# A change to a kernel

A Trainium2 kernel in raw Bass. Each change is traced through the code before it is run; then its result is given, and at the end why.

## The inputs

From the reference program:

~~~python
D_MODEL = 1024
BATCH = 1
SEQ = 512
DEPTH = 2
POOL_GROUPS = 4
POOL_WINDOWS = (2, 4, 8, 16)
POOL_WIDTH = 3 * D_MODEL // 8
POOL_GROUP_DIM = POOL_WIDTH // POOL_GROUPS
CONV_WIDTH = 3 * D_MODEL // 8
HEAD_DIM = 64
DIL_CONFIGS = ((128, 1), (512, 4), (2048, 16))
HEADS_PER_GROUP = 4
ATTN_HEADS = HEADS_PER_GROUP * len(DIL_CONFIGS)
ATTN_WIDTH = ATTN_HEADS * HEAD_DIM
ATTN_OUT_WIDTH = HEADS_PER_GROUP * HEAD_DIM
ROT_DIM = HEAD_DIM // 4
ROPE_THETA = 500000.0
QUERY_BLOCK = 128
N_BRANCHES = 3
IN_SPLITS = (POOL_WIDTH, CONV_WIDTH, CONV_WIDTH, CONV_WIDTH, ATTN_WIDTH, ATTN_WIDTH, ATTN_WIDTH, N_BRANCHES * D_MODEL)
IN_WIDTH = POOL_WIDTH + 3 * CONV_WIDTH + 3 * ATTN_WIDTH + N_BRANCHES * D_MODEL
MEM_LEN = 256
MEM_HEADS = 4
MEM_HEAD_DIM = D_MODEL // 8
MEM_WIDTH = MEM_HEADS * MEM_HEAD_DIM
D_FF = ((8 * D_MODEL // 3 + 127) // 128) * 128
CONV_K = 3
RMS_EPS = 1e-6
GRID_W = 64
CTX_LEN = 256
ROPE_THETA_2 = 10000.0
ROPE_FREQS = HEAD_DIM // 4
A_HEADS = 8
def setup_inputs(seed=0):
    out = dict(first_inputs(seed))
    for name, value in second_inputs(seed + 1).items():
        if name != "x":
            out[name + "_2"] = value
    return out
def setup_inputs(seed=0):
    import zlib
    import numpy as np
    out = dict(_drawn_inputs(seed))
    spreads = {}
    factors = {'b_mod_2': 2.853,
     'norm_g_2': 4.641,
     'qk_norm_a_2': 8.0,
     'diff_lambda_2': 5.485,
     'diff_subln_2': 8.0,
     'sink_c_2': 8.0,
     'rpb_d_2': 8.0}
    for name, (base, spread) in spreads.items():
        noise = np.random.default_rng([zlib.crc32(name.encode()), seed]).standard_normal(out[name].shape)
        drawn = base * np.exp(spread * noise) if base else spread * noise
        out[name] = __import__('jax').numpy.asarray(drawn.astype(out[name].dtype))
    for name, factor in factors.items():
        out[name] = (out[name] * factor).astype(out[name].dtype)
    return out
~~~

## The kernel

This version passes the check below. Parts that the changes do not touch are left out, as marked.

~~~python
from contextlib import ExitStack, contextmanager
import concourse.bass as bass
from concourse import mybir
ALU = mybir.AluOpType
ACT = mybir.ActivationFunctionType
AX = mybir.AxisListType
F32 = mybir.dt.float32
F32R = mybir.dt.float32r
I32 = mybir.dt.int32
P = 128
DEPTH = 2
D = 1024
KB = D // P
T = 512
TC = 256
TA = T + TC
# ... lines 17 to 51 left out
STAGED_AT = 13
LAG = 4
RAW_SLOTS = 4
SLOTS = 2
# ... lines 56 to 59 left out
    def at(self, name, more=0):
        return self.n[name] + more + self.var[name]
    def add(self, name, k=1):
# ... lines 63 to 75 left out
def build(nc, stream, modw, crow, x, mem, params1, positions, consts, poolw, masks, ctx, params2, small2, rope2, band, rpb, out):
    with ExitStack() as stack:
        def sem(name):
            return stack.enter_context(nc.semaphore(name))
        top = [0]
        def place(name, shape, dt=F32, at=None):
            size = 1
            for s in shape[1:]:
                size *= s
            if at is None:
                at = top[0]
                top[0] += -(-size // 8) * 8
            return nc.alloc_sbuf_tensor_at(name, shape, dt, offset=base0 + 4 * at)
# ... lines 89 to 92 left out
        IDENT = place("IDENT", [P, P])
# ... lines 94 to 98 left out
        DEN = place("DEN", [P, 4])
        MX = place("MX", [P, 8])
# ... lines 101 to 135 left out
        PB = place("PB", [P, 2, TA], at=S0)
# ... lines 137 to 180 left out
        LM = place2("LM", [P, 8])
# ... lines 182 to 186 left out
        U2 = place2("U2", [P, IN2, TA])
# ... lines 188 to 202 left out
        PTH = place("PTH", [P, 2, 6, 2, P], F32R, at=S0 + 2 * TA)
        hi4, lo4 = at_u2 - 12 * TA, at_u2 - 4 * TA
        u4, tail = at_u2 + 4 * TA, at_u2 + IN2 * TA
        PS = stack.enter_context(nc.psum_tensor("PS", [P, 8, T], F32))
        FLAT = PS[:].rearrange("p b n -> p (b n)")
        U2R = place("U2R", [P, IN2, TA], F32R, at=at_u2)
        FIRST = dict(ptl=place("PTL_1", [P, 2, 6, 2, P], F32R, at=hi4), kh=place("KH_1", [P, TA], F32R, at=at2[0] - TA),
                     vh=place("VH_1", [P, TA], F32R, at=lo4 + 3 * TA))
        SECOND = dict(ptl=place("PTL_2", [P, 2, 6, 2, P], F32R, at=at_u2))
        FULL_PAIRS, FULL_QB = 2 * 24, 6
        FULL_P = ((PB[:, 0, :], PB[:, 1, :]), tuple(place(f"FULL_P{h}", [P, TA], at=tail + (3 + h) * TA)[:] for h in range(2)))
        FULL_O = place("FULL_O", [P, 2, P], at=tail + 5 * TA)
        FULL_DIAG = place("FULL_DIAG", [P, 2, 2, P], at=tail + 5 * TA + 2 * P)
        assert tail + 6 * TA <= at2[0] - TA
        FULL_NORM = place("FULL_NORM", [P, 2, P], at=at_mr)
        def kept_at(name, places):
            homes = {at: place(f"{name}{j}", [P, TA], F32R, at=at)[:] for j, at in enumerate(dict.fromkeys(places))}
            return tuple(homes[at] for at in places)
        spare, last_home = tail + 6 * TA, at2[0] - TA
# ... lines 222 to 228 stand in the diff
        def plain(k):
            return k < 24
        def all_keys(k):
            return k % FULL_QB < 4
        class Turned:
            def __init__(self, k, at, parts, par, blocks, slots):
                self.k, self.at, self.parts, self.par, self.blocks, self.slots = k, at, parts, par, blocks, slots
                self.n = (blocks[1] - blocks[0]) * (slots[1] - slots[0]) * P
                self.banks = list(dict.fromkeys(p[0] for p in parts))
            def into(self, tile):
                return tile[:, self.par, self.blocks[0]:self.blocks[1], self.slots[0]:self.slots[1], :]
            def source(self):
                shape = FLAT[:, self.at:self.at + self.n]
                return shape.rearrange("p (b q n) -> p b q n", q=self.slots[1] - self.slots[0], n=P)
        def turned_of(k):
            par = k % 2
            if plain(k):
                units = []
                if all_keys(k):
                    for h in range(2):
                        at = (4 + 2 * h) * T
                        units.append(Turned(k, at, [(4 + 2 * h, at + b * P, h, b * P, None) for b in range(4)], par, (0, 4), (h, h + 1)))
                c0 = T if all_keys(k) else 0
                units.append(Turned(k, 5 * T, [(5, 5 * T + (2 * b + h) * P, h, c0 + b * P, None) for b in range(2) for h in range(2)], par, (4, 6), (0, 2)))
                return units
            i = k - 24
            if not all_keys(k):
                at, order = (4 + 2 * par) * T, range(2)
            elif par == 0:
# ... lines 258 to 264 stand in the diff
        PTF = place("PTF", [P, 2, 6, 2, P], at=S0 + 2 * TA)
        def by_scalar(u):
            return not plain(u.k) or u.slots[1] - u.slots[0] == 1
        def by_vector(u):
            return not plain(u.k) or u.slots[1] - u.slots[0] == 2
        def scalar_count(n):
            return sum(by_scalar(u) for u in TURNED[:n + 1])
        def vector_count(n):
# ... lines 273 to 287 stand in the diff
        PAIRS = 2 * 16
        PAIR_P = ((PB[:, 0, :], PB[:, 1, :]), tuple(place(f"PAIR_P{h}", [P, TA], at=Z + h * TA)[:] for h in range(2)))
        DIAG = place("DIAG", [P, 2, P], at=at_mr)
        GRID_BIAS = ((BIAS[:, 0, :], BIAS[:, 1, :]),
                     (place("GRID1_0", [P, BW], at=at_band)[:], place("GRID1_1", [P, BW], at=at_u2 + 4 * TA)[:]))
        def in_band(j):
            return j < 4
        PAIR_QH = tuple(place(f"PAIR_QH{j}", [P, TA if j else T], F32R, at=at)[:] for j, at in enumerate(
            (Z + 2 * TA, lo4 + TA, lo4, lo4 + TA, tail, at_u2 - 5 * TA - 4 * TA, tail, at_u2 + 6 * TA)))
        PAIR_KH = (FIRST["kh"][:],) * 4 + tuple(place(f"PAIR_KH{j}", [P, TA], F32R, at=at)[:] for j, at in enumerate(
            (tail + TA, at_u2 - TA, tail + TA, at_u2 + 10 * TA)))
        PAIR_VH = (FIRST["vh"][:],) * 4 + tuple(place(f"PAIR_VH{j}", [P, TA], F32R, at=at)[:] for j, at in enumerate(
            (tail + 2 * TA, at2[0] - TA, tail + 2 * TA, at2[0] - TA)))
# ... lines 301 to 315 left out
        landed = [sem(f"landed{s}") for s in range(RAW_SLOTS)]
        high_split, split_ready, units_done = sem("high_split"), sem("split_ready"), sem("units_done")
        x_in = sem("x_in")
        taken = [sem("taken0"), sem("taken1")]
        consts_in, mem_in, pool_in, stored = sem("consts_in"), sem("mem_in"), sem("pool_in"), sem("stored")
        passed = sem("passed")
        tables_ready, sin_ready, ang_ready = sem("tables_ready"), sem("sin_ready"), sem("ang_ready")
        x_ready, sq_ready, sq_taken = sem("x_ready"), sem("sq_ready"), sem("sq_taken")
        stat_done, root_ready = sem("stat_done"), sem("root_ready")
        val_ready, hi_ready, lo_ready = sem("val_ready"), sem("hi_ready"), sem("lo_ready")
        pooled, pool_mixed = sem("pooled"), sem("pool_mixed")
        vt_done, vt_ready, roped = sem("vt_done"), sem("vt_ready"), sem("roped")
        s_done, max_ready, exp_done = sem("s_done"), sem("max_ready"), sem("exp_done")
        pt_done, pts_ready, o_done, o_taken, ot_done = sem("pt_done"), sem("pts_ready"), sem("o_done"), sem("o_taken"), sem("ot_done")
        mem_ready, layer_ready = sem("mem_ready"), sem("layer_ready")
        merge_done, gate_taken, ab_taken = sem("merge_done"), sem("gate_taken"), sem("ab_taken")
        conv_ready, silu_ready = sem("conv_ready"), sem("silu_ready")
        rows_in, in2 = sem("rows_in"), sem("in2")
        modw_in = [sem(f"modw_in{s}") for s in range(2)]
        crow_in, crow_ready, mod_used = sem("crow_in"), sem("crow_ready"), sem("mod_used")
        lam_ready, y_ready = sem("lam_ready"), sem("y_ready")
        relu_ready, root_row, hsq_ready = sem("relu_ready"), sem("root_row"), sem("hsq_ready")
        qk_high, qk_staged, v_high, v_staged = sem("qk_high"), sem("qk_staged"), sem("v_high"), sem("v_staged")
        sq_summed = sem("sq_summed")
        y_zero = sem("y_zero")
        of_taken, head_sum, head_normed, mr_ready = sem("of_taken"), sem("head_sum"), sem("head_normed"), sem("mr_ready")
        r_ready, scaled, combined, ptl_ready = sem("r_ready"), sem("scaled"), sem("combined"), sem("ptl_ready")
# ... lines 343 to 349 stand in the diff
        pair_scores, pair_max, pair_exp, pair_inverse = sem("pair_scores"), sem("pair_max"), sem("pair_exp"), sem("pair_inverse")
        pair_diag, pair_turned, pair_high, pair_low = sem("pair_diag"), sem("pair_turned"), sem("pair_high"), sem("pair_low")
        pair_values, pair_out_high, pair_out_low = sem("pair_values"), sem("pair_out_high"), sem("pair_out_low")
        kept_high, kept_low, first_low = sem("kept_high"), sem("kept_low"), sem("first_low")
        grid_in, grid_ready = sem("grid_in"), sem("grid_ready")
        RAW_LAPS = tuple(f"lap{s}" for s in range(RAW_SLOTS))
        MARKS = ("sum", "of", "qkh", "qks", "vh", "vs", "r", "sc", "comb", "ptl", "modw0", "modw1", "crow", "modu", "relu", "y", "hsq", "bias", "in2", "units", "use0", "use1", "consts", "mem", "pool", "x", "sq", "sqt", "stat", "root", "val", "hi", "lo", "pooled", "mixed",
                 "vt", "vtr", "roped", "s", "max", "exp", "pt", "pts", "o", "otk", "merge", "gate", "ab", "conv", "silu", "otd", "w") + RAW_LAPS
# ... lines 358 to 361 left out
        def _(sp):
# ... lines 363 to 369 left out
            sp.dma_start(IDENT[:], consts[:, 0:P]).then_inc(consts_in, 16)
# ... lines 371 to 386 left out
        def _(pool):
# ... lines 388 to 399 left out
            def keep_low(dst, src, hi, n):
                pool.wait_ge(kept_high, n)
                nc.gpsimd.tensor_tensor(dst, src, hi.bitcast(F32), ALU.subtract).then_inc(kept_low, 1)
# ... lines 403 to 407 left out
            def full_keep_low(what, j):
                held, c = keep_of(what, j)
                pool.wait_ge(full_kept, KEEPS.index((what, j)) + 1)
                nc.gpsimd.tensor_tensor(U2R[:, c, :], U2[:, c, :], held.bitcast(F32), ALU.subtract).then_inc(full_kept_low, 1)
            def full_output(k):
                j, qb = k // FULL_QB, k % FULL_QB
                q = slice(qb * P, (qb + 1) * P)
                pool.wait_ge(full_out, k + 1)
                nc.gpsimd.tensor_copy(H2HI[:, j, q], FULL_O[:, k % 2, :])
                pool.drain()
# ... lines 418 to 433 stand in the diff
                pool.wait_ge(x_ready, KB * (DEPTH * 3 + 2 * l + 1))
                nc.gpsimd.memset(Y2[:], 0.0).then_inc(y_zero, 1)
            zero_outputs(0)
            pool.wait_ge(kept_high, 3)
            nc.gpsimd.tensor_tensor(U2R[:, 5, :], U2[:, 5, :], PAIR_VH[0].bitcast(F32), ALU.subtract).then_inc(kept_low, 1)
            kept = 3
            for k in range(PAIRS):
                j, qb = k // 4, k % 4
                for h in range(2):
                    pool.wait_ge(pair_inverse, 2 * k + h + 1)
                    nc.gpsimd.tensor_scalar(DIAG[:, h, :], IDENT[:], MX[:, 4 + h:5 + h], None, ALU.mult).then_inc(pair_diag, 1)
                if j < 7 and qb == 1:
                    kept += 1
                    keep_low(U2R[:, Q_CHUNK[j + 1], :], U2[:, Q_CHUNK[j + 1], :], PAIR_QH[j + 1], kept)
# ... lines 448 to 459 left out
        def _(pe):
# ... lines 461 to 486 left out
            def chunk_pair(hi, lo):
                slots = [(m.n["units"] + x) % SLOTS for x in range(2)]
# ... lines 489 to 513 left out
            def sum_squares(n, clock=18):
                keep_clock(clock)
                for k in range(KB):
                    m.add("sq")
                    pe.wait_ge(sq_ready, m.at("sq"))
                    for c0 in range(0, n, T):
                        c1 = min(c0 + T, n)
                        last = nc.tensor.matmul(FLAT[:, 6 * T + c0:6 * T + c1], ONES[:], SQ[:, k % 2, c0:c1], start=k == 0, stop=k == KB - 1,
                                                skip_group_check=True)
# ... lines 523 to 768 left out
            def chunk2(hi, lo, full, ready=False):
                slot = unit_in()
                set_in(slot)
                parts = ((bank(3 * slot), slice(0, T)), (bank(3 * slot + 1, TC), slice(T, TA)))[:2 if full else 1]
# ... lines 773 to 783 left out
            def chunk2_pair(hi, lo, fulls):
                slots = [(m.n["units"] + x) % SLOTS for x in range(2)]
# ... lines 786 to 789 left out
                def part(x, k):
                    parts = ((bank(3 * slots[x]), slice(0, T)), (bank(3 * slots[x] + 1, TC), slice(T, TA)))[:2 if fulls[x] else 1]
# ... lines 792 to 812 left out
            def attention_pairs(between):
# ... lines 814 to 833 left out
                def turned(k, h):
                    pe.wait_ge(pair_diag, 2 * k + h + 1)
                    n = len(pair_blocks(k))
                    ready = 0
                    for b in list(range(n)) if h == 0 else list(range(2, n)) + [0, 1]:
                        needed = 2 * k - 1 if h == 0 and b < 4 else 2 * k + 1 if h == 1 and b < 2 else 2 * k
                        if needed > ready:
                            pe.wait_ge(pair_low, needed)
                            ready = needed
                        at = pair_turned_at(h, b)
                        last = nc.tensor.matmul(FLAT[:, at:at + P], PAIR_P[k % 2][h][:, b * P:(b + 1) * P], DIAG[:, h, :], start=True, stop=True)
                    last.then_inc(pair_turned, 1)
                def values(k, part):
                    j, par = k // 4, k % 2
# ... lines 848 to 857 left out
                    ptl = (FIRST if in_band(j) else SECOND)["ptl"]
                    vh, vl = PAIR_VH[j], U2R[:, V_CHUNK[j], :]
# ... lines 860 to 878 left out
            def attention_full():
                def scores(k):
# ... lines 881 to 884 left out
                    elif qb == 0:
                        pe.wait_ge(full_kept_low, kept_lows("q" if plain(k) else "k", j))
                    if k:
                        pe.wait_ge(full_exp, 2 * k)
                    q = slice(qb * P, (qb + 1) * P)
                    qh, kh, ql, kl = FULL_QH[j], FULL_KH[j], U2R[:, Q_CHUNK[j], :], U2R[:, K_CHUNK[j], :]
                    o = 0
                    for k0, k1 in ((0, T), (T, TA)) if all_keys(k) else ((T, TA),):
                        for x, (lq, rk) in enumerate(((qh, kh), (qh, kl), (ql, kh))):
                            for h in range(2):
                                rows = slice(h * HD, h * HD + HD)
                                last = nc.tensor.matmul(FLAT[:, 2 * h * T + o:2 * h * T + o + k1 - k0], lq[rows, q], rk[rows, k0:k1],
                                                        start=x == 0, stop=x == 2)
                                if k1 == TA and x == 2:
                                    last.then_inc(full_scores, 1)
                        o += k1 - k0
                def taken_out(n):
                    if by_vector(TURNED[n]):
                        pe.wait_ge(full_low, vector_count(n))
                    else:
# ... lines 905 to 911 stand in the diff
                        for _, at, h, c, adds in (p for p in u.parts if p[0] == b):
# ... lines 913 to 926 stand in the diff
                def values(k, part):
                    j = k // FULL_QB
                    o = outputs_before(k)
                    last_k = k if plain(k) else k + 1
                    units = [TURNED[n] for n in TURNED_FROM[k]]
                    blocks = [b for b in range(6) if any(u.blocks[0] <= b < u.blocks[1] for u in units)]
# ... lines 933 to 946 stand in the diff
                        if plain(k):
                            for h in range(2):
# ... lines 949 to 957 stand in the diff
                    if j < 2:
                        pe.wait_ge(full_exp, 2 * FULL_PAIRS)
                    else:
                        taken_out(len(TURNED) - 1)
                    pe.wait_ge(full_out, 24 + 3 * (j + 1))
                    for c0, c1 in ((0, T), (T, TA)):
                        last = nc.tensor.matmul(FLAT[:, 2 * j * T + c0:2 * j * T + c1], ONES[:], SUB_SQ[j][:, c0:c1], start=True, stop=True)
                    last.then_inc(sub_stat, 1)
# ... lines 966 to 988 stand in the diff
                set_in(0)
                assert m.n["units"] % SLOTS == 0
                pe.wait_ge(split_ready, m.at("units", 2))
                pe.wait_ge(full_out_low, 24)
                out_products(0, range(4), 1)
                sub_statistics(3)
                set_in(1)
# ... lines 996 to 999 left out
            def out_products(slot, ks, logs):
                parts = ((bank(3 * slot), slice(0, T)), (bank(3 * slot + 1, TC), slice(T, TA)))
                if logs is not None:
# ... lines 1003 to 1079 left out
        def _(act):
# ... lines 1081 to 1086 left out
            def split_high():
# ... lines 1088 to 1093 left out
                A(WH[:, d, :], RAW[:, s, :], ACT.Copy).then_inc(high_split, 1)
            def take(dst, n=T):
                p = unit_wait()
                m.add(f"use{p}")
                A(dst, PS[:, 3 * p:3 * p + 1, 0:n], ACT.Copy).then_inc(taken[p], 1)
# ... lines 1099 to 1173 left out
            for l in range(DEPTH):
# ... lines 1175 to 1211 left out
                for q in range(3 * KB):
# ... lines 1213 to 1222 left out
                    if 1 <= q <= 16:
# ... lines 1224 to 1226 left out
                        A(plain_probs(n), plain_probs(n), ACT.Exp, bias=MX[:, 2 + n % 2:3 + n % 2], scale=HD ** -0.5,
                          accum_out=DEN[:, n % 4:n % 4 + 1]).then_inc(exp_done, 1)
                    if 2 <= q <= 17:
# ... lines 1230 to 1232 left out
                        A(PTS[:, n % 2, :], FLAT[:, 2 * T:2 * T + TA], ACT.Copy).then_inc(pts_ready, 1)
                    if q == 19:
                        for jj in range(2):
                            m.add("otd")
                            act.wait_ge(ot_done, m.at("otd"))
                            A(BHI[:, 2 * POOL + jj, :].rearrange("p (i r) -> p r i", r=4), bank(2 + jj).rearrange("p (r i) -> p r i", r=4),
                              ACT.Copy).then_inc(hi_ready, 1)
# ... lines 1240 to 1245 left out
                def merged_high(i):
                    m.add("merge")
                    act.wait_ge(merge_done, m.at("merge"))
                    A(MHI[:, i, :], MT[:, i % 2, :], ACT.Copy, scale=0.5).then_inc(hi_ready, 1)
# ... lines 1250 to 1267 left out
                for c in range(2):
                    m.add("vt")
                    act.wait_ge(vt_done, m.at("vt"))
                    A(VM[:, c, :], bank(4 + c), ACT.Copy).then_inc(vt_ready, 1)
                attention(16, 2, lambda n: FLAT[:, 2 * (n % 2) * T:2 * (n % 2) * T + TC], P ** -0.5, plain_probs)
                for hh in range(HEADS):
                    m.add("otd")
                    act.wait_ge(ot_done, m.at("otd"))
                    A(OMHI[:, hh, :], bank(hh), ACT.Copy).then_inc(hi_ready, 1)
# ... lines 1277 to 1298 left out
                with m.loop(act, FF // 2, units=4, use0=2, use1=2, conv=2, **QUAD) as i:
                    for b in range(2):
# ... lines 1301 to 1308 left out
                        A(FHI[:, bass.ds(2 * i + b, 1), :], FT[:, 0:1, :], ACT.Copy).then_inc(hi_ready, 1)
# ... lines 1310 to 1330 left out
            A(LM[:, 2:4], LM[:, 0:2], ACT.Exp).then_inc(lam_ready, 1)
# ... lines 1332 to 1352 left out
            def take2(dst, scale):
                p = unit_wait()
                m.add(f"use{p}")
                A(dst, FLAT[:, 3 * p * T:3 * p * T + TA].unsqueeze(1), ACT.Identity if scale else ACT.Copy, scale=HD ** -0.5 if scale else 1.0).then_inc(taken[p], 1)
                split_high()
            def attention_full():
                def keep(what, j):
                    held, c = keep_of(what, j)
                    A(held, U2[:, c, :], ACT.Copy).then_inc(full_kept, 1)
                def exps(k, h):
                    n = TA if all_keys(k) else TC
                    act.wait_ge(full_max, 2 * k + h + 1)
                    A(FULL_P[k % 2][h][:, 0:n], FLAT[:, 2 * h * T:2 * h * T + n], ACT.Exp, bias=MX[:, 2 + h:3 + h],
# ... lines 1366 to 1372 stand in the diff
                    act.wait_ge(full_values, outputs_before(k) + 1)
                    A(SUB_O[j][:, q], PS[:, 7, 0:2 * P], ACT.Copy)
                    A(SUB_SQ[j][:, q], PS[:, 7, 0:2 * P], ACT.Square, scale=P ** -0.5).then_inc(full_out, 1)
                def bias_rows_in(head):
                    rows = slice(head * (DR + 1), (head + 1) * (DR + 1))
                    act.dma_start(bias_rows[rows, :, :], rpb[head, :, :].unsqueeze(1).to_broadcast([DR + 1, HD, 2 * HD - 1])).then_inc(rows_in, 16)
                def sub_log(j):
                    act.wait_ge(sub_stat, j + 1)
                    A(SUB_ROOT[j], FLAT[:, 2 * j * T:2 * j * T + TA], ACT.Ln, bias=COL[:, 0:1]).then_inc(sub_logs, 1)
                for k in range(-1, FULL_PAIRS + 3):
# ... lines 1383 to 1407 stand in the diff
                                m.add("roped")
                                act.wait_ge(roped, m.at("roped", DEPTH * 2 * QKV))
                            keep(w, j)
                sub_log(2)
                sub_log(3)
                act.drain()
                for j in range(4):
                    A(SUB_ROOT[j], SUB_ROOT[j], ACT.Exp, scale=-0.5).then_inc(sub_root, 1)
                for j in range(4):
                    act.wait_ge(sub_val, j + 1)
                    A(H2HI[:, 4 + j, :], SUB_O[j], ACT.Copy).then_inc(sub_high, 1)
# ... lines 1419 to 1423 left out
            def attention_pairs():
                def keep(dst, chunk):
                    A(dst, U2[:, chunk, :], ACT.Copy).then_inc(kept_high, 1)
                def exps(k, h):
# ... lines 1428 to 1432 left out
                    A(p, p, ACT.Exp, bias=MX[:, 2 + h:3 + h], accum_out=DEN[:, h:h + 1]).then_inc(pair_exp, 1)
                def turned_high(k, h):
                    act.wait_ge(pair_turned, 2 * k + h + 1)
                    n, at = pair_keys(k), pair_turned_at(h, 0)
                    A(PTH[:, k % 2, 0:n // P, h, :], FLAT[:, at:at + n].rearrange("p (b n) -> p b n", n=P), ACT.Copy).then_inc(pair_high, 1)
# ... lines 1438 to 1469 left out
            def v_to_tokens(c):
                m.add("vt")
                act.wait_ge(vt_done, m.at("vt"))
                A(U2[:, c, :], FLAT[:, 6 * T:6 * T + TA], ACT.Copy).then_inc(vt_ready, 1)
            def head_squares(c):
# ... lines 1475 to 1477 left out
                A(SQ[:, c % 2, :], U2[:, c, :], ACT.Square, scale=HD ** -0.5).then_inc(hsq_ready, 1)
            def head_root(c):
# ... lines 1480 to 1482 left out
                inverse_root(TMP[:, c % 2, :], FLAT[:, 6 * T:6 * T + TA]).then_inc(root_row, 1)
            for l in range(DEPTH):
# ... lines 1485 to 1496 left out
                for t, c in enumerate(IN_ORDER):
# ... lines 1498 to 1507 left out
                    if t in (STAGED_AT, STAGED_AT + 1):
                        c = 4 * (t - STAGED_AT)
                        if l == 0:
                            held, _ = keep_of("qk"[t - STAGED_AT], 0)
                            A(held, U2[:, c, :], ACT.Copy).then_inc(full_kept, 1)
                        else:
                            n = TA if c else T
                            A((PAIR_KH if c else PAIR_QH)[0], U2[:, c, 0:n], ACT.Copy).then_inc(kept_high, 1)
# ... lines 1516 to 1519 left out
                def of_y2(k, dst, n):
# ... lines 1521 to 1523 left out
                    A(dst[:, 0:n], FLAT[:, 3 * p * T:3 * p * T + n], ACT.Square, scale=D ** -0.5).then_inc(taken[p], 1)
# ... lines 1525 to 1533 left out
                with m.loop(act, QUARTERS, units=2 * KB, use0=KB, use1=KB, val=KB, w=2 * KB, **{name: 2 * KB // RAW_SLOTS for name in RAW_LAPS}):
                    with m.loop(act, KB // 4, units=4, use0=2, use1=2, val=4, **QUAD) as i:
                        for c in range(4):
                            p = unit_wait()
                            m.add(f"use{p}")
                            A(TMP[:, p, 0:n2], FLAT[:, 3 * p * T:3 * p * T + n2], ACT.Relu).then_inc(relu_ready, 1)
# ... lines 1540 to 1542 left out
                            A(GHI[:, bass.ds(4 * i + c, 1), 0:n2], TMP[:, p:p + 1, 0:n2], ACT.Copy).then_inc(hi_ready, 1)
# ... lines 1544 to 1560 left out
        def _(dve):
            m = Marks(*MARKS)
            TT = nc.vector.tensor_tensor
# ... lines 1564 to 1566 left out
            STT = nc.vector.scalar_tensor_tensor
# ... lines 1568 to 1573 left out
            def par(c):
# ... lines 1575 to 1680 left out
            for l in range(DEPTH):
# ... lines 1682 to 1883 left out
                with m.loop(dve, FF // 2, use0=2, use1=2, units=4, silu=2, hi=2, modw0=1, modw1=1, **QUAD) as i:
                    for b in range(2):
# ... lines 1886 to 1892 left out
                        STT(FC[:, 0, :], UA[:, 0, 6:6 + T], PL[:, bass.ds(j + C_CONVF, 1)], FC[:, 0, :], ALU.mult, ALU.add).then_inc(conv_ready, 1)
# ... lines 1894 to 1899 left out
                        TT(FT[:, 0, :], FC[:, 0, :], bank(3), ALU.mult).then_inc(taken[1], 1)
# ... lines 1901 to 1969 left out
            def turn(c):
                u = U2[:, c, 0:T]
# ... lines 1972 to 1974 left out
                TT(RT2[:], RT2[:], S2[:], ALU.mult)
                TT(u, u, C2[:], ALU.mult)
                dve.drain()
                TT(u, u, RT2[:], ALU.add)
                dve.drain()
            def attention_full():
                def maximum(k, h):
# ... lines 1982 to 2022 stand in the diff
                for j in range(4):
                    dve.wait_ge(sub_high, j + 1)
                    TT(H2LO[:, 4 + j, :], SUB_O[j], H2HI[:, 4 + j, :].bitcast(F32), ALU.subtract).then_inc(sub_low, 1)
                dve.drain()
            def attention_pairs():
                def maximum(k, h):
                    j, qb, n = k // 4, k % 4, pair_keys(k)
                    p, local = PAIR_P[k % 2][h], pair_blocks(k)[:-2]
                    if in_band(j):
                        c = (3 - qb + local[0]) * P
                        added, least = BAND[:, c:c + n - TC], SM[:, 4 * HD + j + 4 * h:4 * HD + j + 4 * h + 1]
# ... lines 2034 to 2044 left out
                    TS(MX[:, 2 + h:3 + h], MX[:, 1:2], -1.0, None, ALU.mult).then_inc(pair_max, 1)
                def inverse(k, h):
                    dve.wait_ge(pair_exp, 2 * k + h + 1)
                    d = DEN[:, h:h + 1]
                    if in_band(k // 4):
                        TT(d, d, ES[:, h:h + 1], ALU.add)
                        dve.drain()
                    nc.vector.reciprocal(MX[:, 4 + h:5 + h], d).then_inc(pair_inverse, 1)
                def turned_low(k, h):
                    dve.wait_ge(pair_high, 2 * k + h + 1)
                    n, at = pair_keys(k), pair_turned_at(h, 0)
                    ptl = (FIRST if in_band(k // 4) else SECOND)["ptl"]
                    TT(ptl[:, k % 2, 0:n // P, h, :], FLAT[:, at:at + n].rearrange("p (b n) -> p b n", n=P),
                       PTH[:, k % 2, 0:n // P, h, :].bitcast(F32), ALU.subtract).then_inc(pair_low, 1)
# ... lines 2059 to 2082 left out
            for l in range(DEPTH):
# ... lines 2084 to 2090 left out
                for t, c in enumerate(IN_ORDER):
                    split_low()
                    if l == 0 and 4 <= t < 9:
                        h = t - 4
                        dve.wait_ge(root_row, h + 1)
                        STT(U2[:, h, :], U2[:, h, :], QKG[:, 3 + h:4 + h], TMP[:, h % 2, :], ALU.mult, ALU.mult).then_inc(head_normed, 1)
# ... lines 2097 to 2104 left out
                    if t == STAGED_AT + 2 and l == 0:
                        dve.wait_ge(full_kept, 2)
                        TT(U2R[:, 0, :], U2[:, 0, :], FULL_QH[0].bitcast(F32), ALU.subtract)
                        TT(U2R[:, 4, :], U2[:, 4, :], FULL_KH[0].bitcast(F32), ALU.subtract).then_inc(full_first, 1)
                    if t == STAGED_AT + 2 and l:
                        dve.wait_ge(kept_high, 2)
                        TT(U2R[:, 0, 0:T], U2[:, 0, 0:T], PAIR_QH[0].bitcast(F32), ALU.subtract)
                        TT(U2R[:, 4, :], U2[:, 4, :], PAIR_KH[0].bitcast(F32), ALU.subtract).then_inc(first_low, 1)
# ... lines 2113 to 2131 left out
                with m.loop(dve, QUARTERS, units=2 * KB, use0=KB, use1=KB, relu=KB, hi=KB, w=2 * KB, **{name: 2 * KB // RAW_SLOTS for name in RAW_LAPS}):
                    with m.loop(dve, KB // 4, units=4, use0=2, use1=2, relu=4, hi=4, **QUAD) as i:
                        for c in range(4):
# ... lines 2135 to 2139 left out
                            STT(TMP[:, p, 0:n2], FLAT[:, 3 * p * T:3 * p * T + n2], 0.0, TMP[:, p, 0:n2], ALU.max, ALU.mult).then_inc(taken[p], 1)
# ... lines 2141 to 2144 left out
                            TT(GLO[:, bass.ds(4 * i + c, 1), 0:n2], TMP[:, p:p + 1, 0:n2], GHI[:, bass.ds(4 * i + c, 1), 0:n2].bitcast(F32),
                               ALU.subtract).then_inc(lo_ready, 1)
                            dve.drain()
                    with m.loop(dve, KB // 4, units=4, use0=2, use1=2, **QUAD) as i:
                        for c in range(4):
# ... lines 2150 to 2154 left out
                            TT(y, y, FLAT[:, 3 * p * T:3 * p * T + n2].unsqueeze(1), ALU.add).then_inc(taken[p], 1)
# ... lines 2156 to 2160 left out
def kernel(**inputs):
# ... lines 2162 to 2169 left out
    units = []
# ... lines 2171 to 2194 left out
    order = np.r_[pairs, 4 * P:IN2 * P]
# ... lines 2196 to 2208 left out
    par = np.stack([np.concatenate([columns(a[n][l]) for n in (
# ... lines 2210 to 2270 left out
~~~

## The check

Each version is built for the chip and then run in the instruction-level simulator with its race detector on. The run must end, and the outputs must be finite and agree with the reference within bounds. A version can fail by a data race, a semaphore race, a deadlock, NaN or inf, wrong values, a read of memory that it has not written, or a refusal by the build. The simulator fills memory that was never written with NaN and refuses most reads of bytes that still belong to an earlier tile. The race detector takes semaphore waits and drains, with what follows from them, as order. Queue order serves between TensorE's matmuls and transposes, except in the row-tile case below; on another engine it does not order a compute instruction's write after an earlier compute instruction's read, whatever the distance. It also counts as data races, when nothing orders them, two engines on one PSUM bank and 32-partition quadrant, reads included; two matmuls from different row tiles of one tiling mode into one bank and quadrant; and two Pool instructions in which different Q7 cores both read or both write the same 16 partitions, the cores being counted from each operand's start partition. A wait on an engine's compute instruction covers its earlier compute instructions. Most reads of SBUF or PSUM bytes last written under another tensor's name are refused, padding included.

## Change 1, to the kernel above

~~~diff
--- before.py
+++ after.py
@@ -222,7 +222,7 @@
         assert spare + TA <= last_home
         FULL_QH = kept_at("FULL_QH", (spare, lo4 + TA, lo4, lo4 + TA, tail, u4, tail, at_u2 + 6 * TA))
         FULL_KH = kept_at("FULL_KH", (last_home,) * 4 + (tail + TA, u4 + TA, tail + TA, at_u2 + 10 * TA))
-        FULL_VH = kept_at("FULL_VH", (lo4 + 3 * TA,) * 4 + (tail + 2 * TA, last_home) * 2)
+        FULL_COMB = tuple(place(f"FULL_COMB{h}", [P, TA], at=at)[:] for h, at in enumerate((tail + 2 * TA, spare)))
         SUB_O = tuple(place(f"SUB_O{j}", [P, TA], at=lo4 + j * TA)[:] for j in range(4))
         SUB_SQ = tuple(place(f"SUB_SQ{j}", [P, TA], at=hi4 + j * TA)[:] for j in range(4))
         SUB_ROOT = FULL_P[0] + FULL_P[1]
@@ -258,7 +258,7 @@
                 at, order = 4 * T, range(6)
             else:
                 at, order = 5 * T + TC, (2, 3, 4, 5, 0, 1)
-            parts = [((at + b * P) // T, at + b * P, h, b * P, h) for b in order for h in range(2)]
+            parts = [((at + b * P) // T, at + b * P, 0, b * P, None) for b in order]
             return [Turned(k, at, parts, i // 2 % 2, (0, 6 if all_keys(k) else 2), (i % 2, i % 2 + 1))]
         TURNED = [u for k in range(FULL_PAIRS) for u in turned_of(k)]
         TURNED_FROM = {k: [n for n, u in enumerate(TURNED) if u.k == k] for k in range(FULL_PAIRS)}
@@ -273,15 +273,17 @@
             return sum(by_vector(u) for u in TURNED[:n + 1])
         def bank_user(n, bank_):
             return max([x for x in range(n) if bank_ in TURNED[x].banks], default=None)
+        def diagonals_of(k):
+            return 2 * min(k + 1, 24) + max(k - 23, 0)
         def outputs_before(k):
             return k if plain(k) else 24 + (k - 24) // 2
         Q_CHUNK, K_CHUNK, V_CHUNK = (0, 1, 2, 3, 6, 7, 8, 9), (4,) * 4 + (10, 11, 12, 13), (5,) * 4 + (14, 15, 16, 17)
-        KEEPS = [("q", 0), ("k", 0), ("q", 1), ("q", 2), ("q", 3)] + [(x, j) for j in range(4, 8) for x in "qkv"]
+        KEEPS = [("q", 0), ("k", 0), ("q", 1), ("q", 2), ("q", 3)] + [(x, j) for j in range(4, 8) for x in "qk"]
         KEEP_AT = {(6 * j + 1, "q"): ("q", j + 1) for j in range(7)}
-        KEEP_AT.update({(6 * j + 2 + x, "kv"[x]): ("kv"[x], j + 1) for j in range(3, 7) for x in range(2)})
+        KEEP_AT.update({(6 * j + 2, "k"): ("k", j + 1) for j in range(3, 7)})
         def keep_of(what, j):
-            held = {"q": FULL_QH, "k": FULL_KH, "v": FULL_VH}[what]
-            return held[j], {"q": Q_CHUNK, "k": K_CHUNK, "v": V_CHUNK}[what][j]
+            held = {"q": FULL_QH, "k": FULL_KH}[what]
+            return held[j], {"q": Q_CHUNK, "k": K_CHUNK}[what][j]
         def kept_lows(what, j):
             return KEEPS.index((what, j)) - 1
         PAIRS = 2 * 16
@@ -343,7 +345,7 @@
         full_scores, full_max, full_exp, full_inverse = sem("full_scores"), sem("full_max"), sem("full_exp"), sem("full_inverse")
         full_diag, full_turned, full_high, full_low = sem("full_diag"), sem("full_turned"), sem("full_high"), sem("full_low")
         full_values, full_out, full_out_low = sem("full_values"), sem("full_out"), sem("full_out_low")
-        full_spread, full_norm = sem("full_spread"), sem("full_norm")
+        full_spread, full_norm, full_combined = sem("full_spread"), sem("full_norm"), sem("full_combined")
         full_kept, full_kept_low, full_first = sem("full_kept"), sem("full_kept_low"), sem("full_first")
         sub_stat, sub_logs, sub_root = sem("sub_stat"), sem("sub_logs"), sem("sub_root")
         sub_val, sub_high, sub_low = sem("sub_val"), sem("sub_high"), sem("sub_low")
@@ -418,16 +420,17 @@
                 nc.gpsimd.tensor_tensor(H2LO[:, j, q], FULL_O[:, k % 2, :], H2HI[:, j, q].bitcast(F32), ALU.subtract).then_inc(full_out_low, 1)
             for k in range(FULL_PAIRS + 2):
                 if k < FULL_PAIRS:
-                    for h in range(2):
+                    if 2 <= k < 26:
+                        pool.wait_ge(full_spread, k - 1)
+                    if k >= 26:
+                        pool.wait_ge(full_turned, TURNED_FROM[k - 2][0] + 1)
+                    for h in range(2 if plain(k) else 1):
                         pool.wait_ge(full_inverse, 2 * k + h + 1)
                         r = MX[:, 4 + 2 * (k % 2) + h:5 + 2 * (k % 2) + h]
-                        if plain(k) or h == 0:
-                            nc.gpsimd.tensor_scalar(FULL_DIAG[:, k % 2, h, :], IDENT[:], r, None, ALU.mult).then_inc(full_diag, 1)
-                        else:
-                            nc.gpsimd.tensor_scalar(FULL_DIAG[:, k % 2, h, :], IDENT[:], r, LM[:, 4:5], ALU.mult, ALU.mult).then_inc(full_diag, 1)
+                        nc.gpsimd.tensor_scalar(FULL_DIAG[:, k % 2, h, :], IDENT[:], r, None, ALU.mult).then_inc(full_diag, 1)
                 if k >= 2 and plain(k - 2):
                     full_output(k - 2)
-                for what in "qkv":
+                for what in "qk":
                     if (k - 1, what) in KEEP_AT:
                         full_keep_low(*KEEP_AT[k - 1, what])
             def zero_outputs(l):
@@ -905,7 +908,11 @@
                         pe.wait_ge(full_high, scalar_count(n))
                 def turned(n, banks):
                     u = TURNED[n]
-                    pe.wait_ge(full_exp if plain(u.k) else full_diag, 2 * u.k + 1 + max(p[2] for p in u.parts))
+                    if plain(u.k):
+                        pe.wait_ge(full_exp, 2 * u.k + 1 + max(p[2] for p in u.parts))
+                    else:
+                        pe.wait_ge(full_diag, diagonals_of(u.k))
+                        pe.wait_ge(full_combined, u.k - 23)
                     for b in banks:
                         if bank_user(n, b) is not None:
                             taken_out(bank_user(n, b))
@@ -913,14 +920,12 @@
                             if plain(u.k):
                                 last = nc.tensor.transpose(FLAT[:, at:at + P], FULL_P[u.k % 2][h][:, c:c + P], IDENT[:])
                                 continue
-                            last = nc.tensor.matmul(FLAT[:, at:at + P], FULL_P[u.k % 2][h][:, c:c + P], FULL_DIAG[:, u.k % 2, h, :],
-                                                    start=adds is None or adds == 0, stop=adds is None or adds == 1, skip_group_check=True)
+                            last = nc.tensor.matmul(FLAT[:, at:at + P], FULL_COMB[u.k % 2][:, c:c + P], FULL_DIAG[:, u.k % 2, 0, :],
+                                                    start=True, stop=True, skip_group_check=True)
                     if banks[-1] == u.banks[-1]:
                         last.then_inc(full_turned, 1)
                 def norms(k):
-                    pe.wait_ge(full_diag, 2 * k + 2)
-                    if k:
-                        pe.wait_ge(full_out, k)
+                    pe.wait_ge(full_diag, diagonals_of(k))
                     for h in range(2):
                         last = nc.tensor.matmul(PS[h * HD:(h + 1) * HD, 7, 2 * P:3 * P], ONES[:, h * HD:(h + 1) * HD], FULL_DIAG[:, k % 2, h, :], start=True, stop=True)
                     last.then_inc(full_spread, 1)
@@ -933,14 +938,8 @@
                     if part == 0:
                         for n in TURNED_FROM[last_k]:
                             taken_out(n)
-                        if k % FULL_QB == 0 and not plain(k):
-                            pe.wait_ge(full_kept_low, kept_lows("v", j))
                         if o:
                             pe.wait_ge(full_out, o)
-                        if plain(k):
-                            pe.wait_ge(full_norm, k + 1)
-                    ptl = SECOND["ptl"]
-                    vh, vl = FULL_VH[j], U2R[:, V_CHUNK[j], :]
                     half = len(blocks) // 2
                     for b in blocks[half * part:len(blocks) if part else half]:
                         kb = b if all_keys(k) or plain(k) else 4 + b
@@ -949,9 +948,8 @@
                                 last = nc.tensor.matmul(PS[h * HD:(h + 1) * HD, 7, 0:P], U2[:, V_CHUNK[j], kb * P + h * HD:kb * P + (h + 1) * HD],
                                                         PTF[:, k % 2, b, h, :], start=b == blocks[0], stop=b == blocks[-1], skip_group_check=True)
                             continue
-                        for x, (lv, rp) in enumerate(((vh, PTH), (vh, ptl), (vl, PTH))):
-                            last = nc.tensor.matmul(PS[:, 7, 0:2 * P], lv[:, kb * P:(kb + 1) * P], rp[:, units[0].par, b, :, :].rearrange("p q n -> p (q n)"),
-                                                    start=b == blocks[0] and x == 0, stop=b == blocks[-1] and x == 2)
+                        last = nc.tensor.matmul(PS[:, 7, 0:2 * P], U2[:, V_CHUNK[j], kb * P:(kb + 1) * P],
+                                                PTF[:, units[0].par, b, :, :].rearrange("p q n -> p (q n)"), start=b == blocks[0], stop=b == blocks[-1])
                     if part:
                         last.then_inc(full_values, 1)
                 def sub_statistics(j):
@@ -966,23 +964,19 @@
                 for k in range(-1, FULL_PAIRS + 3):
                     if k + 1 < FULL_PAIRS:
                         scores(k + 1)
-                    if 1 <= k <= 24:
-                        norms(k - 1)
                     if 0 <= k < FULL_PAIRS and plain(k):
                         for n in TURNED_FROM[k]:
                             turned(n, TURNED[n].banks)
-                    if 24 < k <= FULL_PAIRS and len(TURNED[TURNED_FROM[k - 1][0]].banks) > 1:
+                    if 24 < k <= FULL_PAIRS:
                         n = TURNED_FROM[k - 1][0]
-                        turned(n, TURNED[n].banks[1:])
-                    if 24 <= k < FULL_PAIRS:
-                        n = TURNED_FROM[k][0]
-                        turned(n, TURNED[n].banks[:1])
+                        turned(n, TURNED[n].banks)
                     if k == FULL_PAIRS + 1:
                         sub_statistics(0)
                         sub_statistics(1)
                     if 1 <= k <= 24:
                         values(k - 1, 0)
                         values(k - 1, 1)
+                        norms(k - 1)
                     if k >= 27:
                         values((k - 3) // 2 * 2 if (k - 24) % 2 else (k - 4) // 2 * 2, 0 if (k - 24) % 2 else 1)
                 sub_statistics(2)
@@ -1366,7 +1360,7 @@
                       accum_out=DEN[:, h:h + 1]).then_inc(full_exp, 1)
                 def turned_high(n):
                     act.wait_ge(full_turned, n + 1)
-                    A(TURNED[n].into(PTF if plain(TURNED[n].k) else PTH), TURNED[n].source(), ACT.Copy).then_inc(full_high, 1)
+                    A(TURNED[n].into(PTF), TURNED[n].source(), ACT.Copy).then_inc(full_high, 1)
                 def sub_output(k):
                     j, qb = k // FULL_QB - 4, k % FULL_QB
                     q = slice(qb * P, (qb + 2) * P)
@@ -1383,25 +1377,26 @@
                     if k == FULL_PAIRS + 2:
                         sub_log(0)
                         sub_log(1)
-                    if 1 <= k <= 24:
-                        act.wait_ge(full_spread, k)
-                        A(FULL_NORM[:, (k - 1) % 2, :], PS[:, 7, 2 * P:3 * P], ACT.Copy).then_inc(full_norm, 1)
-                    if 0 <= k < FULL_PAIRS and plain(k):
-                        for n in TURNED_FROM[k]:
-                            if by_scalar(TURNED[n]):
-                                turned_high(n)
-                    if 24 < k <= FULL_PAIRS:
-                        turned_high(TURNED_FROM[k - 1][0])
+                    if 2 <= k <= 25:
+                        act.wait_ge(full_spread, k - 1)
+                        A(FULL_NORM[:, k % 2, :], PS[:, 7, 2 * P:3 * P], ACT.Copy).then_inc(full_norm, 1)
+                    halves = [n for n in TURNED_FROM[k] if by_scalar(TURNED[n])] if 0 <= k < 24 else []
+                    if halves:
+                        turned_high(halves[0])
                     if k + 1 < FULL_PAIRS:
                         exps(k + 1, 0)
                         exps(k + 1, 1)
                         if k + 2 == FULL_PAIRS:
                             act.preload_act_table(ACT.Ln)
+                    if halves:
+                        turned_high(halves[1])
+                    if 24 < k <= FULL_PAIRS:
+                        turned_high(TURNED_FROM[k - 1][0])
                     if k >= 28 and k % 2 == 0:
                         sub_output(k - 4)
                     if k >= 26 and k % 2 == 0 and (k - 26) // 2 < BIAS_HEADS:
                         bias_rows_in((k - 26) // 2)
-                    for what in "qkv":
+                    for what in "qk":
                         if (k, what) in KEEP_AT:
                             w, j = KEEP_AT[k, what]
                             if (w, j) == ("q", 4):
@@ -1982,41 +1977,48 @@
                     n = TA if all_keys(k) else TC
                     dve.wait_ge(full_scores, 2 * k + h + 1)
                     nc.vector.reduce_max(MX[:, 2 + h:3 + h], FLAT[:, 2 * h * T:2 * h * T + n], AX.X, negate=True).then_inc(full_max, 1)
-                def inverse(k, h):
-                    dve.wait_ge(full_exp, 2 * k + h + 1)
-                    c = 4 + 2 * (k % 2) + h
-                    nc.vector.reciprocal(MX[:, c:c + 1], DEN[:, h:h + 1]).then_inc(full_inverse, 1)
+                def inverse(k):
+                    c = 4 + 2 * (k % 2)
+                    if k >= 2:
+                        dve.wait_ge(full_diag, diagonals_of(k - 2))
+                    if plain(k):
+                        for h in range(2):
+                            dve.wait_ge(full_exp, 2 * k + h + 1)
+                            nc.vector.reciprocal(MX[:, c + h:c + h + 1], DEN[:, h:h + 1]).then_inc(full_inverse, 1)
+                        return
+                    dve.wait_ge(full_exp, 2 * k + 2)
+                    nc.vector.reciprocal(MX[:, c:c + 2], DEN[:, 0:2]).then_inc(full_inverse, 2)
+                    dve.drain()
+                    STT(MX[:, c + 1:c + 2], MX[:, c + 1:c + 2], LM[:, 4:5], DEN[:, 0:1], ALU.mult, ALU.mult)
+                    dve.drain()
+                def combine(k):
+                    c = 5 + 2 * (k % 2)
+                    if k >= 26:
+                        dve.wait_ge(full_turned, TURNED_FROM[k - 2][0] + 1)
+                    n = TA if all_keys(k) else TC
+                    STT(FULL_COMB[k % 2][:, 0:n], FULL_P[k % 2][1][:, 0:n], MX[:, c:c + 1], FULL_P[k % 2][0][:, 0:n], ALU.mult, ALU.add).then_inc(full_combined, 1)
                 def turned_low(n):
-                    u = TURNED[n]
-                    if plain(u.k):
-                        dve.wait_ge(full_turned, n + 1)
-                        nc.vector.tensor_copy(u.into(PTF), u.source()).then_inc(full_low, 1)
-                        return
-                    dve.wait_ge(full_high, scalar_count(n))
-                    TT(u.into(SECOND["ptl"]), u.source(), u.into(PTH).bitcast(F32), ALU.subtract).then_inc(full_low, 1)
+                    dve.wait_ge(full_turned, n + 1)
+                    nc.vector.tensor_copy(TURNED[n].into(PTF), TURNED[n].source()).then_inc(full_low, 1)
                 def output(k):
                     dve.wait_ge(full_values, k + 1)
+                    dve.wait_ge(full_norm, k + 1)
                     if k >= 2:
                         dve.wait_ge(full_out_low, k - 1)
                     TT(FULL_O[:, k % 2, :], PS[:, 7, 0:P], FULL_NORM[:, k % 2, :], ALU.mult).then_inc(full_out, 1)
-                for k in range(-1, FULL_PAIRS + 1):
-                    more = k + 1 < FULL_PAIRS
-                    if more:
+                for k in range(-1, FULL_PAIRS):
+                    if 2 <= k <= 25:
+                        output(k - 2)
+                    if k + 1 < FULL_PAIRS:
                         maximum(k + 1, 0)
                         maximum(k + 1, 1)
-                    if k < 0 or plain(k) or k == 24:
-                        for n in TURNED_FROM[k] if 0 <= k < 24 else ():
-                            if by_vector(TURNED[n]):
-                                turned_low(n)
-                        if k >= 1:
-                            output(k - 1)
-                        inverse(k + 1, 0)
-                        inverse(k + 1, 1)
-                    else:
-                        turned_low(TURNED_FROM[k - 1][0])
-                        if more:
-                            inverse(k + 1, 0)
-                            inverse(k + 1, 1)
+                    if k >= 24:
+                        combine(k)
+                    for n in TURNED_FROM[k] if 0 <= k < 24 else ():
+                        if by_vector(TURNED[n]):
+                            turned_low(n)
+                    if k + 1 < FULL_PAIRS:
+                        inverse(k + 1)
                 for j in range(4):
                     dve.wait_ge(sub_root, j + 1)
                     STT(SUB_O[j], SUB_O[j], QKG[:, 2:3], SUB_ROOT[j], ALU.mult, ALU.mult).then_inc(sub_val, 1)
~~~

### Trace

1. Hunks, in order.
 - FULL_VH goes. FULL_COMB0/1 ([P, TA], F32) arrive at `tail + 2 * TA` and `spare`.
 - Non-plain Turned parts become one entry per block.
 - `diagonals_of` is added; KEEPS and KEEP_AT lose "v"; semaphore `full_combined` is added.
 - Pool: new waits before FULL_DIAG, and one diagonal per non-plain k.
 - PE: turned reads FULL_COMB; norms moves behind values and loses its full_out wait; values drops the full_norm and V-low waits and reads U2 and PTF in F32.
 - ACT: always writes PTF; the FULL_NORM copy comes one trip later; the halves are split around exps.
 - DVE: inverse rewritten, combine added, output one trip later and waiting on full_norm.

2. Arithmetic. Before, slot k summed P0·diag(1/D0) and P1·diag(LM4/D1). Now `STT(MX[c+1], MX[c+1], LM[:, 4:5], DEN[:, 0:1], mult, mult)` gives LM4·D0/D1. combine gives P0 + P1·that, and the diagonal holds 1/D0. The product equals the old sum, so no value is lost. The STT operands are F32 SBUF, all starting at partition 0, hence legal. The first drain separates the reciprocal from the STT that reads it; the second separates the STT from combine's scalar read.

3. Counts. Plain k gives two diagonals and non-plain one: diagonals_of(23)=48, (24)=49, (47)=72. full_inverse reaches 2k+2 either way, since the non-plain reciprocal carries `then_inc(full_inverse, 2)`; Pool waits 2k+1 = 49 at k=24. The Trainium skill's overview says compute semaphores step by 1. Is 2 refused? The printed lines show no builder check, so this remains a small doubt. full_combined is 1 after combine(24), and turned(24) waits k-23=1; at 47 both are 24.

4. MX reuse. inverse(k) overwrites columns that Pool read for diagonal k-2; `dve.wait_ge(full_diag, diagonals_of(k - 2))` orders that. Column c+1 was read by DVE's own combine(k-2), and queue order would not suffice. For k=26, combine(24) runs in trip 24, then inverse(25) drains twice in that trip, then inverse(26) writes in trip 25. The drains order it.

5. DEN and FULL_P. exps(k+1) overwrites DEN after full_max of k+1, which DVE issues after inverse(k). FULL_P[k%2] is next overwritten by exps(k+2), behind maximum(k+2) in DVE trip k+1, after combine(k) in trip k. For plain k its reader is PE's turned(k), ahead of scores(k+2), whose result leads to that maximum. SUB_ROOT reuses FULL_P: sub_log waits sub_stat, from PE trip 49, after turned(47) waited for full_combined 24.

6. FULL_COMB bytes. `tail + 2 * TA` lies between KH[4] (tail+TA) and FULL_P0 (tail+3TA). `spare` was FULL_QH[0], last read by scores(5); DVE first writes it at k=25, behind full_scores. Both are written under their own names before the PE read, over the same 0:TA or 0:TC columns that the 6 or 2 blocks read. Rewriting at k≥26 waits `full_turned, TURNED_FROM[k - 2][0] + 1`. Other tenants of `spare` are in left-out lines.

7. FULL_DIAG. Pool k=2 waits full_spread 1 (norms(0)); k=25 waits 24 (norms(23)); k=26 waits turned(24). Each matches the last PE reader of that parity.

8. Bank 7 at PE trip k: values(k-1) waits full_out k-1, so output(k-2) has read; output itself waited `full_norm, k + 1`, so ACT's copy has finished too. norms(k-1) follows on PE with no unfinished accumulation: its start clears bits in bank 7, as the PSUM page of the Trainium skill describes, but values(k-1) has closed. DVE output(k-1) starts only after full_norm k, hence after norms(k-1). ACT and DVE reads are therefore never concurrent. values(0) has no predecessor; values(24) waits full_out 24. The removed full_norm and full_out waits are covered.

9. FULL_NORM[k%2] is rewritten at ACT trip k+2 after full_spread k+1. norms(k) follows values(k), which waited full_out k, beyond output(k-2). Ordered.

10. Banks 4–6. Unit 24 uses 4,5; unit 25 uses 6,5; bank_user waits for the previous reader per bank, through full_high for non-plain units. PTF[par]: turned_high(28) at ACT trip 29 overwrites what values(24) read, after sub_output(24) waited full_values 25 in trip 28. turned_high(24) follows turned(24) on PE, later than values(22).

11. V operand. U2 V chunks 14–17 are written as U2 by v_to_tokens on ACT. PE waits later ACT increments (full_exp, full_high), which cover those writes. No U2R low now lands there. KH[5] overwrites chunk 5 at ACT trip 26, after exps(27) waited a maximum that follows output(23), thus values(23). F32 with F32, 256 columns, fits one bank.

12. KEEPS order: q0,k0,q1,q2,q3,q4,k4,q5,k5…; ACT issues q4 at 19, k4 at 20, q5 at 25, k5 at 26. kept_lows("k",4)=5 matches the Pool lows q1–q4,k4.

13. Deadlock? Trip k=2: PE trip 1 gives norms(0); ACT copies; DVE output(0), then maximum(3). ACT's halves[0] needs turned(2), whose banks are freed by ACT trip 1 and DVE trip 1. Middle, k=25: output(23) needs ACT trip 25, which needs PE trip 24, which needs Pool diagonal 23 from DVE trip 22. Last: combine(47) needs turned(45) from PE trip 46; turned(47) is in PE trip 48, and ACT takes it in trip 48. Every edge goes back to an earlier point.

14. The riskiest new access is FULL_NORM and bank 7 sharing, closed by `dve.wait_ge(full_norm, k + 1)` with values' full_out wait. What remains is unseen users of `spare` and the increment of 2. The forecast is a pass.

Verdict before the run: it passes the check (chance of passing: 83 in 100).

### Result

The version deadlocked.

~~~text
DeadlockException: Deadlock detected!
simulate(): machine quiescent with 29 timeline(s) still parked — deadlock:
  core 0 I-15635: parked on SemWait { wait: SyncWait { sync_type: semaphore, id: 177, ant_name: Some("full_turned"), wait_mode: sem_ge_imm, wait_value: Some(58), wait_reg: None }, receive_overhead_ns: 8 }
  core 0 I-20652: parked on SemWait { wait: SyncWait { sync_type: semaphore, id: 172, ant_name: Some("full_scores"), wait_mode: sem_ge_imm, wait_value: Some(57), wait_reg: None }, receive_overhead_ns: 7 }
  core 0 I-22587: parked on SemWait { wait: SyncWait { sync_type: semaphore, id: 105, ant_name: Some("split_ready"), wait_mode: sem_ge_reg, wait_value: None, wait_reg: Some("SP_tmp_207") }, receive_overhead_ns: 0 }
  core 0 I-687: parked on SemWait { wait: SyncWait { sync_type: semaphore, id: 177, ant_name: Some("full_turned"), wait_mode: sem_ge_imm, wait_value: Some(58), wait_reg: None }, receive_overhead_ns: 8 }
  core 0 I-8479: parked on SemWait { wait: SyncWait { sync_type: semaphore, id: 179, ant_name: Some("full_low"), wait_mode: sem_ge_imm, wait_value: Some(25), wait_reg: None }, receive_overhead_ns: 29 }
[cut]
~~~

## Trying a fix

The tensor engine is parked on `full_low` at 25, a count nothing supplies. `by_vector` still returns true for every unit with `not plain(u.k)`. The 24 plain pairs hold 56 units, of which 24 are vector units, so `vector_count(56)` is 25. Unit 57 (k=25) needs bank 5, whose previous user is unit 56 (k=24), and `taken_out(56)` takes the `full_low` branch. The change removed `turned_low` for non-plain pairs, so DVE stops at 24; step 10 wrongly assumed `full_high` there. Unit 57 never raises `full_turned` to 58, awaited by `turned_high(57)` and Pool's k=27; `maximum(28, 0)` awaits `full_scores` 57. The repair must make `by_vector` match what DVE drains. Doing it in the predicate also mends `values` and `sub_statistics`, which call `taken_out` too.

~~~diff
--- before.py
+++ after.py
@@ -267,5 +267,5 @@
             return not plain(u.k) or u.slots[1] - u.slots[0] == 1
         def by_vector(u):
-            return not plain(u.k) or u.slots[1] - u.slots[0] == 2
+            return plain(u.k) and u.slots[1] - u.slots[0] == 2
         def scalar_count(n):
             return sum(by_scalar(u) for u in TURNED[:n + 1])
~~~

Non-plain units now wait on `full_high`: `scalar_count(56)` is 33, 32 plain halves plus unit 56, and ACT supplies it in trip 25 before PE needs it in trip 26. Plain units keep their counts, 24 on `full_low`. Later `values` and `sub_statistics` calls follow ACT copies, the only readers of those banks. The stretch past PE's wait for unit 57 was never run, so a fault there, or an unseen tenant of `spare`, could show; the recounted order argues against one. Chance of passing: 87 in 100.

The patched version passed the check.

The run confirms the predicate as the cure, though the patched version was not run on a chip. It adds no order beyond the hand-over that ACT now makes and gives up no part of the change. The forecast's "ACT copies, the only readers of those banks" is too wide: `sub_statistics(0)` and `sub_statistics(1)` use banks 0 to 3, which DVE's `reduce_max` also read, and wait for `full_exp`.

## Why change 1 failed

A wait can pass only if its count is no more than the increments its producers issue. The rule comes from the code, and the Trainium skill's hang guide lists unsatisfiable waits as a cause; a chip would hang too. Before the change, DVE's subtraction for each non-plain unit supplied the `full_low` increment that the predicate promised.

The trace in hindsight. Step 10 went wrong: "bank_user waits for the previous reader per bank, through full_high for non-plain units". It assumed a branch that `taken_out` did not take; the printed test is `if by_vector(TURNED[n]):`, and evaluating the unchanged `by_vector` for one non-plain unit would have shown it.

Step 13 repeated the error: "Every edge goes back to an earlier point". It tested k=2, k=25 and the last trips but not PE trip 26, where the first wait on a non-plain unit's reader stands, and it counted neither `full_low` nor `full_high`.

The doubt in step 3 over `then_inc(full_inverse, 2)` came to nothing in the check: the patched version keeps it and passes. So did the doubt over unseen users of `spare`.

To carry over. When a change removes one engine's share of a staged hand-over, recount every semaphore that share incremented against the helpers that compute wait values, unchanged predicates such as `by_vector` included. Do it at the first trip that waits on the reader of a unit of the altered phase.
